# A change to a kernel

A Trainium2 kernel in raw Bass. Each change is traced through the code before it is run; then its result is given, and at the end why.

## The inputs

From the reference program:

~~~python
D_MODEL = 1024
BATCH = 1
SEQ = 256
DEPTH = 1
SB_HEADS = 8
SB_HEAD_DIM = 64
SB_WIDTH = SB_HEADS * SB_HEAD_DIM
SB_BLOCK = 128
GLA_HEADS = 4
GLA_DK = 64
GLA_DV = 128
GLA_KW = GLA_HEADS * GLA_DK
GLA_VW = GLA_HEADS * GLA_DV
GLA_RANK = 16
GLA_TAU = 16.0
GLA_CHUNK = 64
D_FF = 2816
CONV_WIDTH = 3
EPS = 1e-6
IN_SIZES = (SB_WIDTH, SB_WIDTH, SB_WIDTH,
            GLA_KW, GLA_KW, GLA_VW, GLA_VW,
            GLA_RANK,
            D_MODEL, D_MODEL)
IN_TOTAL = sum(IN_SIZES)
D_POOL = D_MODEL // 2
POOL_WINDOWS = (2, 4, 8, 16)
N_POOL_GROUPS = len(POOL_WINDOWS)
POOL_GROUP_DIM = D_POOL // N_POOL_GROUPS
V_HEAD_DIM = 64
N_HEADS = (D_MODEL // 2) // V_HEAD_DIM
D_ATTN = N_HEADS * V_HEAD_DIM
D_MIX = D_POOL + D_ATTN
QK_NOPE_DIM = 64
QK_ROPE_DIM = 32
QK_DIM = QK_NOPE_DIM + QK_ROPE_DIM
Q_LORA_RANK = D_MODEL // 4
KV_LORA_RANK = D_MODEL // 8
ROPE_THETA = 10000.0
Q_BLOCK = 128
D_IN_PROJ = D_POOL + Q_LORA_RANK + KV_LORA_RANK + QK_ROPE_DIM
N_EXPERTS = 32
def setup_inputs(seed=0):
    out = dict(first_inputs(seed))
    for name, value in second_inputs(seed + 1).items():
        if name != "x":
            out[name + "_2"] = value
    return out
def setup_inputs(seed=0):
    import zlib
    import numpy as np
    out = dict(_drawn_inputs(seed))
    spreads = {}
    factors = {'b_gate': 2.955, 'conv_b': 3.005, 'b_gate_up_2': 8.0, 'b_down_2': 8.0, 'b_router_2': 3.091}
    for name, (base, spread) in spreads.items():
        noise = np.random.default_rng([zlib.crc32(name.encode()), seed]).standard_normal(out[name].shape)
        drawn = base * np.exp(spread * noise) if base else spread * noise
        out[name] = __import__('jax').numpy.asarray(drawn.astype(out[name].dtype))
    for name, factor in factors.items():
        out[name] = (out[name] * factor).astype(out[name].dtype)
    return out
~~~

## The kernel

This version passes the check below. Parts that the changes do not touch are left out, as marked.

~~~python
from contextlib import ExitStack
import numpy as np
import concourse.bass as bass
from concourse import mybir
from concourse.alu_op_type import AluOpType as ALU
F32 = mybir.dt.float32
F32R = mybir.dt.float32r
I32 = mybir.dt.int32
U32 = mybir.dt.uint32
ACT = mybir.ActivationFunctionType
X = mybir.AxisListType.X
P = 128
T = 256
NB = T // P
D = 1024
KT = D // P
EPS = 1e-6
SB_H, SB_D = 8, 64
GLA_H, GLA_DK, GLA_DV, CH = 4, 64, 128, 64
KW, VW, RANK = 256, 512, 16
# ... lines 21 to 29 left out
SLOTS = 64
OVER = (T * TOPK) // (SLOTS + 1)
JOBS = E + OVER + 1
RING = 6
CW = 2048
GU, DN = 8, 4
# ... lines 36 to 42 stand in the diff
             b_gate=25)
ROWS_A, ROWS_B = 128, 41
RESULTS = (
    [("vec", "dve")] + [(f"xT{b}{h}", "dve") for h in range(2) for b in range(2)] + [("vecb", "dve")]
# ... lines 47 to 50 left out
    + [(f"c{h}", "dve") for h in range(4)] + [(f"gate{n}", "act") for n in range(4)]
    + [(f"c{h}", "dve") for h in range(4, 8)] + [("kend", "act"), ("att0", "act"), ("att1", "act"), ("o0", "dve")]
    + [("gate4", "act"), ("gate5", "act"), ("ds0", "dve"), ("ds1", "dve"), ("o1", "dve"), ("gate6", "act"),
       ("gate7", "act"), ("og0", "act"), ("og1", "act"), ("ogt0", "dve"), ("ogt1", "dve")]
    + [(f"y{n}", "dve") for n in range(8)] + [("wo00", "dve"), ("wo01", "dve"), ("wo10", "dve")]
    + [("hT00", "dve"), ("hT10", "dve"), ("wo11", "dve"), ("hT01", "dve"), ("hT11", "dve"), ("rb1", "dve")]
# ... lines 57 to 71 left out
class Results:
    def __init__(self, order, s, banks, first=0):
        self.at = {name: n for n, (name, _) in enumerate(order)}
# ... lines 75 to 77 left out
    def filled(self, name):
        return self.s.filled, self.at[name] + 1
    def drained(self, name):
        n = self.at[name]
        who = self.order[n][1]
        return drained_sem(self.s, who), sum(w == who for _, w in self.order[: n + 1])
# ... lines 84 to 100 left out
def front_chunks(w):
    def cols(m, c0, n, k0=0, kt=4):
# ... lines 103 to 112 left out
    for c, n, user in ((512, 416, "lat1"), (0, 512, "u1")):
        second += [(cols(w["w_in_2"], c, n, 4 * h), (4, n), user) for h in range(2)]
    second.append((cols(w["w_q_b_2"], 0, 768, 0, 2), (2, 768), "qq11"))
    second.append((w["w_kv_b_2"].rearrange("p (o n) -> p o n", o=1), (1, 1024), "kv11"))
    second.append((w["w_pool_2"].rearrange("g c d -> c g d"), (4, 128), "pm1"))
    for h in range(2):
        second += [(cols(w["w_out_2"], 512 * n, 512, 4 * h), (4, 512), f"p{'pa'[h]}{n}1") for n in range(2)]
# ... lines 120 to 132 left out
def load_vectors(g, queue, table, places, landed):
    for name, r0 in places.items():
        m = g.w["vectors"][name]
        n = int(np.prod(m.shape)) // P
        queue.dma_start(table[r0:r0 + n, :], m.rearrange("a (k p) -> (a k) p", p=P)).then_inc(landed, 16)
# ... lines 138 to 140 left out
        self.r1, self.r2 = Results(RESULTS, s, banks), Results(RESULTS2, Filled2(s), banks, first=6)
# ... lines 142 to 145 left out
def build(nc, w, out):
    with ExitStack() as ctx:
        s = Semaphores(lambda name: ctx.enter_context(nc.semaphore(name)))
        banks = [ctx.enter_context(nc.psum_tensor(f"bank{n}", [P, 512], F32)) for n in range(8)]
        def into(stack):
            def new(name, shape, dtype=F32):
                return stack.enter_context(nc.sbuf_tensor(name, [P, *shape], dtype))
            return new
        t = Buffers()
# ... lines 155 to 161 stand in the diff
        t.y_T = t.x_n[:].rearrange("p b (k n) -> p (b k) n", n=T)
        flat = t.sb_s[:].rearrange("p h n -> p (h n)")
        t.o_gla = flat[:, 0:1024].rearrange("p (b n) -> p b n", b=NB)
        t.o_n = flat[:, 1024:2048].rearrange("p (b n) -> p b n", b=NB)
        t.o_glaT = flat[:, 2048:3072].rearrange("p (k n) -> p k n", k=4)
# ... lines 167 to 193 left out
    before = g.n_moe // RING if slot < RING else 0
    return g.s.job_landed(slot), e * 16 + 16 * (before + 1)
def chunk(g, n, shape):
    k, m = shape
    return g.t.ring[:, n % RING, 0:k * m].rearrange("p (k m) -> p k m", k=k)
def split_used(g, n):
    return (g.s.w_used, n // 2 + 1) if n % 2 == 0 else g.r1.filled(g.first[n][2])
def split_parts(g, n):
    hi, lo = g.t.w_hi[:, n % HI, :], g.t.ring_r[:, n % RING, :]
    return hi.rearrange("p (k m) -> p k m", k=4), lo.rearrange("p (k m) -> p k m", k=4)
def sync_program(g, sp):
    s, w, t = g.s, g.w, g.t
    def load(n, src, shape):
        sp.dma_start(chunk(g, n, shape), src).then_inc(s.landed[n % RING], 16)
    load_vectors(g, sp, t.vec_a, VEC_A, s.vec_in)
    sp.wait_ge(s.x_in[0], 16)
    for n, (src, shape, _) in enumerate(g.first):
        if n == 3:
            sp.wait_ge(s.vec_b_in, 16 * (len(VEC_B) + 1))
        if n >= RING + SPLIT:
            sp.wait_ge(*g.r1.filled(g.first[n - RING][2]))
# ... lines 215 to 219 left out
    def load_ffn(i, kind, turns=0, i0=0):
# ... lines 221 to 226 left out
        sp.dma_start(dst, src).then_inc(s.landed[n % RING], 16)
    for i, kind in ((0, "a"), (0, "g"), (1, "a"), (0, "o"), (1, "g"), (2, "a")):
        n = ffn_chunk(g, kind, i)
        sp.wait_ge(*g.r1.filled(g.first[n - RING][2]))
# ... lines 231 to 246 left out
    for n, (src, shape, _) in enumerate(g.second):
# ... lines 248 to 250 left out
        else:
            sp.wait_ge(*g.r2.filled(g.second[n - RING][2]))
# ... lines 253 to 261 left out
    sp.wait_ge(*g.r2.filled("pm1"))
# ... lines 263 to 270 left out
    sp.wait_ge(*g.r2.filled("pp11"))
    load_gu(0, 1)
    sp.wait_ge(*g.r2.filled("av1"))
    load_stage(1, 0)
    sp.wait_ge(s.msq_ready, NORM_AT["mla"] + 1)
    sp.wait_ge(*g.r2.filled("pa11"))
# ... lines 277 to 327 left out
def gpsimd_program(g, pool):
# ... lines 329 to 362 left out
    pool.tensor_tensor(t.gain2[:], vec(t, "norm_end", 0, KT), vec(t, "attn_norm", 0, KT), ALU.mult).then_inc(s.gains, 1)
    pool.tensor_tensor(t.w_router[:], t.w_router[:], spread(vec(t, "ffn_norm", 0, KT), E), ALU.mult).then_inc(s.gains, 1)
# ... lines 365 to 374 left out
    def ffn_lo(i, i0):
# ... lines 376 to 379 left out
        pool.tensor_tensor(t.ff_lo[:, 1, :], t.ring[:, slot, :], t.ff_hi[:, slot, :].bitcast(F32),
                           ALU.subtract).then_inc(s.ff_lo_pool, 1)
    ffn_lo(0, 0)
    rsqrt("ffn")
    for h in range(2):
        pool.wait_ge(s.h_rounded, 2 * h + 2)
        pool.tensor_tensor(h_part(t.h_lo, 1, h), h_part(t.h_nT, 1, h), h_part(t.h_hi, 1, h).bitcast(F32),
                           ALU.subtract).then_inc(s.h_split_pool, 1)
# ... lines 388 to 393 left out
    mean, r1 = t.rstd[:, k, 0:NB], t.rstd[:, k1, 0:NB]
# ... lines 395 to 431 left out
    pool.tensor_tensor(t.diff[:], t.diff[:], t.u_pad[:, :, 16:], ALU.subtract).then_inc(s.diff_ready, 1)
    rsqrt("pool")
    for c in range(2):
        slot = slot_use(g.n_second + 9 + c)[0]
        pool.wait_ge(s.pa_rounded, c + 1)
        pool.tensor_tensor(t.ring_r[:, slot, :], t.ring[:, slot, :], t.pa_hi[:, c, :].bitcast(F32),
                           ALU.subtract).then_inc(s.pa_split, 1)
# ... lines 439 to 441 left out
    with pool.Fori(0, STAGED - 1) as m:
        last = pool.value_load(t.job_last[0:1, bass.ds(m, 1)], min_val=0, max_val=E + OVER - 1)
        for pair in range(AHEAD):
# ... lines 445 to 447 left out
            for q in range(4):
                cols = slice(1024 * q, 1024 * q + 1024)
                ins = pool.tensor_copy(pair_slot(g, pair)[:, cols], t.stage[:, pair, cols])
# ... lines 451 to 455 left out
def scalar_program(g, act):
    s, t, w, r1, r2 = g.s, g.t, g.w, g.r1, g.r2
# ... lines 458 to 467 left out
    act.dma_start(t.vec_c[0:PAIRS, :], w["vectors"]["ffn_norm"].rearrange("a (k n) -> (a k) n", k=PAIRS)).then_inc(
# ... lines 469 to 472 left out
    act.dma_start(t.w_ga[:], w["w_in"][:, OFF_GA:OFF_GA + RANK].rearrange("(k p) n -> p k n", p=P)).then_inc(
        s.small_in, 16)
    act.dma_start(t.w_alpha[0:RANK, :], w["w_alpha_up"]).then_inc(s.small_in, 16)
# ... lines 476 to 478 left out
    def take(r, name, dst, src, scale=1.0, fn=ACT.Copy):
        act.wait_ge(*r.filled(name))
        act.activation(dst, src, fn, scale=scale).then_inc(r.drained(name)[0], 1)
    def pair(r, name):
        return r.bank(name)[:].rearrange("p (k n) -> p k n", k=2)
    def w_hi(n):
# ... lines 485 to 490 stand in the diff
    for n in range(2):
        take(r1, f"sbq{n}", t.sb_q[:, 2 * n:2 * n + 2, :], pair(r1, f"sbq{n}"), scale=SB_D ** -0.5)
    w_hi(4)
# ... lines 494 to 496 left out
    w_hi(5)
    for n in range(2):
        take(r1, f"sbk{n}", t.sb_k[:, 2 * n:2 * n + 2, :], pair(r1, f"sbk{n}"))
    w_hi(6)
    act.wait_ge(s.small_in, 16 * 5)
    act.wait_ge(*r1.drained("vecb"))
    act.activation(t.w_ga_hl[:, 0], t.w_ga[:], ACT.Copy).then_inc(s.w_ga_rounded, 1)
    w_hi(7)
    w_hi(8)
# ... lines 506 to 509 left out
    for half in range(2):
# ... lines 511 to 513 left out
        hs = slice(4 * half, 4 * half + 4)
        log_term(t.sb_l[:, hs, :], t.z[:, hs, :], s.sb_log)
        for n in ((9, 10), (11, 12, 13))[half]:
            w_hi(n)
    for n in range(2):
        take(r1, f"gr{n}", t.gr[:, 2 * n:2 * n + 2, :], pair(r1, f"gr{n}"))
    w_hi(14)
    act.wait_ge(*r1.drained("al"))
    log_term(t.al_l[:], t.a_pre[:], s.al_log)
    def weights_of_half(half):
        hs = slice(4 * half, 4 * half + 4)
        act.wait_ge(s.sb_arg, half + 1)
        act.activation(t.sb_l[:, hs, :], t.z[:, hs, :], ACT.Exp).then_inc(s.sb_w, 1)
    def gate(n):
        act.wait_ge(*r1.filled(f"gate{n}"))
        if n >= 4:
            for i in range(2):
                ins = act.activation(t.gates[:, 2 * n + i, :], pair(r1, f"gate{n}")[:, i, :], ACT.Sigmoid,
                                     bias=vec(t, "b_gate", 2 * n + i))
                if i == 0:
                    step(ins)
            ins.then_inc(s.drained_act, 1)
            return
        for i in range(2):
            ins = act.activation(t.gates[:, 2 * n + i, :], pair(r1, f"gate{n}")[:, i, :], ACT.Identity,
                                 bias=vec(t, "b_gate", 2 * n + i))
            if i == 0:
                step(ins)
        ins.then_inc(s.drained_act, 1)
    weights_of_half(0)
    w_hi(15)
# ... lines 545 to 548 left out
    for n in range(2):
        gate(n)
    w_hi(16)
    w_hi(17)
    for n in range(2, 4):
        gate(n)
    w_hi(18)
    weights_of_half(1)
    take(r1, "kend", t.k_end[:], r1.bank("kend")[:].rearrange("p (b n) -> p b n", b=NB))
    for n in range(2):
        act.wait_ge(*r1.filled(f"att{n}"))
        for q in range(2):
            rows = slice(CH * q, CH * q + CH)
            ins = act.activation(t.att[rows, 4 * n:4 * n + 4, rows],
                                 r1.bank(f"att{n}")[rows].rearrange("p (k n) -> p k n", k=4)[:, :, rows], ACT.Copy)
            if q == 0:
                step(ins)
        ins.then_inc(s.drained_act, 1)
    act.preload_act_table(ACT.Sigmoid)
    act.wait_ge(*r1.drained("gr1"))
# ... lines 569 to 579 stand in the diff
        act.activation(t.a_pad[:, q, :, 2:], g.banks[4 + q][:].rearrange("p (k n) -> p k n", k=2),
                       ACT.Copy).then_inc(s.ff_pad, 1)
    def gelu(i, q):
        act.wait_ge(s.ff_conv, i + 1)
        act.activation(t.ff_ge[:, q], t.ff_c[:, q], ACT.Gelu_apprx_tanh).then_inc(s.ff_gelu, 1)
    def ffn_hi(kind, turns, i0):
        n = ffn_chunk(g, kind, i0)
        act.wait_ge(s.landed[n % RING], turns * 16 + 16 * (n // RING + 1))
        act.activation(t.ff_hi[:, n % RING, :], t.ring[:, n % RING, :], ACT.Copy).then_inc(s.ff_hi_done, 1)
    def ffn_step(i, q, turns, i0):
# ... lines 590 to 593 left out
        ffn_hi("o", turns, i0)
        if i0 + 1 < FF_STEPS:
            ffn_hi("g", turns, i0 + 1)
        act.wait_ge(s.ff_prod, i + 1)
# ... lines 598 to 604 stand in the diff
    act.preload_act_table(ACT.Gelu_apprx_tanh)
    for h in range(2):
        for b in range(NB):
            act.wait_ge(s.h_normed, 2 * h + b + 1)
            act.activation(h_part(t.h_hi, b, h), h_part(t.h_nT, b, h), ACT.Copy).then_inc(s.h_rounded, 1)
# ... lines 610 to 625 left out
    act.wait_ge(*r2.filled("nT11"))
    act.wait_ge(s.h_gained, NB)
    for b in range(NB):
        act.activation(t.h[:, b, :], t.x_n[:, b, :], ACT.Copy,
# ... lines 630 to 634 left out
    for b in range(NB):
        for n in range(2):
            src = r2.bank(f"kv{b}{n}")[:].rearrange("p (h x) -> p h x", h=4)
            hs = slice(4 * n, 4 * n + 4)
            act.wait_ge(*r2.filled(f"kv{b}{n}"))
            step(act.activation(t.k_tok[:, b, hs, 0:NOPE], src[:, :, 0:NOPE], ACT.Copy))
            act.activation(t.v_tok[:, b, hs, :], src[:, :, NOPE:], ACT.Copy).then_inc(r2.drained("kv00")[0], 1)
# ... lines 642 to 644 left out
    for n in range(2):
        act.wait_ge(*r2.filled(f"pm{n}"))
# ... lines 647 to 668 left out
    for c in range(2):
        slot, value = slot_use(g.n_second + 9 + c)
        act.wait_ge(s.landed[slot], value)
        act.activation(t.pa_hi[:, c, :], t.ring[:, slot, :], ACT.Copy).then_inc(s.pa_rounded, 1)
# ... lines 673 to 675 left out
    act.activation(t.bias_hl[:], t.bias_raw[:], ACT.Copy).then_inc(s.bias_hi, 1)
# ... lines 677 to 689 left out
    act.activation(t.pos_T[0:E, :], g.banks[4][0:E, 0:T], ACT.Copy).then_inc(s.pos_T_ready, 1)
    def y_high(m, o):
# ... lines 692 to 694 left out
        act.activation(t.y_hi[:], g.banks[4][:], ACT.Copy, scale=t.slot_gate[:, 0:1]).then_inc(s.y_hi_ready, 1)
    def mix(m, o):
        act.wait_ge(s.weights_turned, nth(m, o, 1, 1))
        act.wait_ge(s.combined, nth(m, o, 2, 2))
        act.activation(t.spread[:], g.banks[5][:, 0:T], ACT.Copy).then_inc(s.mix_ready, 1)
        act.activation(t.slot_gate[:], g.banks[5][:, T:T + 1], ACT.Copy).then_inc(s.mix_ready, 1)
    def sigmoid(m, o):
# ... lines 702 to 704 left out
        act.activation(t.sig[:], t.gate, ACT.Sigmoid, scale=SWIGLU_ALPHA).then_inc(s.sig_ready, 1)
    def turned_act(m, o):
        act.wait_ge(s.act_turned, nth(m, o, 1, 1))
        for q in range(2):
            act.activation(t.act_T[:, 2 * q:2 * q + 2, :],
                           g.banks[7][:, 256 * q:256 * q + 256].rearrange("p (k n) -> p k n", k=2),
                           ACT.Copy).then_inc(s.act_T_ready, 1)
# ... lines 712 to 732 left out
    act.activation(t.h[:, 0, :], t.bias_raw[:], ACT.Copy, scale=t.rstd[:, NORM_AT["end2"], 0:1]).then_inc(
# ... lines 734 to 739 left out
def vector_program(g, dve):
    s, t, w, r1, r2 = g.s, g.t, g.w, g.r1, g.r2
# ... lines 742 to 753 left out
    def finish_mean(name, widths):
        k, m = NORM_AT[name], len(widths)
        for n in sorted(set(widths)):
            cols = [i for i, x in enumerate(widths) if x == n]
# ... lines 758 to 766 left out
    def out_of(r, name):
        dve.wait_ge(*r.filled(name))
# ... lines 769 to 772 left out
    bank, done = out_of(r1, "vec")
# ... lines 774 to 779 left out
        bank, done = out_of(r1, f"{prefix}{b}{h}")
        dve.tensor_tensor(dst[:, 4 * h:4 * h + 4, b * P:(b + 1) * P], bank[:].rearrange("p (k n) -> p k n", k=4),
                          spread(vec(t, gain, 4 * h, 4), P), ALU.mult).then_inc(done, 1)
    def split_lo(n):
        dve.wait_ge(s.w_rounded, n + 1)
        dve.tensor_tensor(t.ring_r[:, n % RING, :], t.ring[:, n % RING, :], t.w_hi[:, n % HI, :].bitcast(F32),
                          ALU.subtract).then_inc(s.w_split, 1)
# ... lines 787 to 793 left out
    for h in range(2):
# ... lines 795 to 799 left out
        dve.tensor_tensor(t.x_lo[:, ks, :], x_whole[:, ks, :], t.x_hi[:, ks, :].bitcast(F32),
                          ALU.subtract).then_inc(s.x_split, 1)
    split_lo(1)
    bank, done = out_of(r1, "vecb")
# ... lines 804 to 819 left out
        part = float(np.float32(two_pi if bits == 30 else np.floor(two_pi * 2.0 ** bits) / 2.0 ** bits))
        parts.append(part)
        two_pi -= part
    for part in parts:
# ... lines 824 to 836 left out
    dve.tensor_tensor(t.w_ga_hl[:, 1], t.w_ga[:], t.w_ga_hl[:, 0].bitcast(F32), ALU.subtract).then_inc(s.w_ga_split, 1)
    split_lo(7)
    for b in range(NB):
        bank, done = out_of(r1, f"sbv{b}")
        dve.tensor_copy(t.sb_v[:, b, :], bank[:]).then_inc(done, 1)
    def two(r, name):
        bank, done = out_of(r, name)
# ... lines 844 to 852 left out
    def arguments_of(half):
        for h in range(4 * half, 4 * half + 4):
            bank, done = out_of(r1, f"c{h}")
            dve.tensor_tensor(t.z[:, h, :], t.z[:, h, :], bank[:, 0:384], ALU.subtract).then_inc(done, 1)
# ... lines 857 to 865 left out
    bank, done = two(r1, "gq")
    dve.tensor_scalar(t.g_q[:], bank, GLA_DK ** -0.5, None, ALU.mult).then_inc(done, 1)
    bank, done = two(r1, "gk")
# ... lines 869 to 873 left out
        bank, done = out_of(r1, f"gv{b}")
        dve.tensor_copy(t.g_v[:, b, :], bank[:]).then_inc(done, 1)
    split_lo(12)
    bank, done = out_of(r1, "ga")
    dve.tensor_copy(t.ga_T[0:RANK, :], bank[0:RANK, 0:T]).then_inc(done, 1)
    split_lo(13)
    bank, done = two(r1, "al")
# ... lines 881 to 890 left out
    for k in range(2):
        by_chunk = t.cum[:, k, :].rearrange("p (c n) -> p c n", n=CH)
        ends = t.cum[:, k, CH - 1:T:CH]
        ins = dve.tensor_tensor(t.dec_e[:, k, :].rearrange("p (c n) -> p c n", n=CH), by_chunk, spread(ends, CH),
                                ALU.subtract)
# ... lines 896 to 898 left out
    split_lo(15)
# ... lines 900 to 905 left out
    for n in (16, 17, 18):
        split_lo(n)
    arguments_of(1)
    def sb_out(n):
        bank, done = two(r1, f"o{n}")
        dve.tensor_copy(t.o_sb[:, 2 * n:2 * n + 2, :], bank).then_inc(done, 1)
# ... lines 912 to 916 left out
    split_lo(19)
    for c in range(3):
# ... lines 919 to 922 left out
        for h in range(GLA_H):
            rows, k = slice(GLA_DK * (h % 2), GLA_DK * (h % 2) + GLA_DK), h // 2
# ... lines 925 to 932 left out
            if (c, h) in ((1, 3), (2, 3)):
                ins.then_inc(s.drained_dve, 1)
                dve.wait_ge(s.drained_dve, r1.drained(f"ds{c - 1}")[1])
# ... lines 936 to 941 stand in the diff
    step(dve.tensor_tensor(t.o_n, t.o_gla, t.o_gla, ALU.mult))
    step(dve.tensor_reduce(t.msq[:, NORM_AT["gla"], 0:8], on_heads, X, ALU.add))
    finish_mean("gla", [GLA_DV] * 8)
# ... lines 945 to 947 left out
    dve.tensor_tensor(on_heads, o_heads, spread(t.rstd[:, NORM_AT["gla"], 0:8], GLA_DV),
                      ALU.mult).then_inc(s.o_n_ready, 1)
    for n in range(2):
# ... lines 951 to 956 stand in the diff
        if f >= 2:
# ... lines 958 to 965 stand in the diff
        bank, done = out_of(r1, f"wo{n}{b}")
        cols = slice(512 * n, 512 * n + 512)
        dve.tensor_tensor(t.h[:, b, cols], t.h[:, b, cols], bank[:], ALU.add).then_inc(done, 1)
    def ffn_lo(kind, i, i0):
        slot = ffn_chunk(g, kind, i0) % RING
        dve.wait_ge(s.ff_hi_done, ffn_made(kind, i)[0])
        if i0 > 0:
# ... lines 973 to 981 stand in the diff
    add_mixed(1, 1)
    dve.wait_ge(*r1.drained("wo11"))
    mean_squares_with_act("ffn")
    for b in range(NB):
        turned("hT", t.h_nT, "norm_ffn", b, 1)
    have_rstd("ffn")
    for b in range(NB):
        dve.tensor_scalar(t.h_diag[:, b, :], t.ident[:], rstd("ffn", b), None, ALU.mult).then_inc(s.h_diag_ready, 1)
    dve.wait_ge(*r1.drained("hT11"))
    scale, done = out_of(r1, "rb1")
    for h in range(2):
# ... lines 993 to 997 left out
        dve.tensor_tensor(h_part(t.h_lo, 0, h), h_part(t.h_nT, 0, h), h_part(t.h_hi, 0, h).bitcast(F32),
                          ALU.subtract).then_inc(s.h_split, 1)
    conv_b = VEC_A["conv_b"]
    def ffn(i, q, i0):
# ... lines 1002 to 1023 left out
        dve.tensor_tensor(t.u_lo[:, q], t.ff_u[:, q], t.u_hi[:, q].bitcast(F32), ALU.subtract).then_inc(s.ff_u, 1)
# ... lines 1025 to 1031 left out
    def add_rows(b, n):
        cols = slice(512 * n, 512 * n + 512)
        dve.tensor_tensor(t.h[:, b, cols], t.h[:, b, cols], g.banks[2 * b + n][:], ALU.add).then_inc(s.rows_added, 1)
    def turned_rows(b, h):
        bank, done = out_of(r2, f"nT{b}{h}")
# ... lines 1037 to 1062 left out
    bank, done = out_of(r2, "rb")
# ... lines 1064 to 1091 left out
        bank, done = two(r2, f"u{n}")
        dve.tensor_tensor(t.u_pad[:, 2 * n:2 * n + 2, 16:], bank,
                          t.token_scale[:].unsqueeze(1).to_broadcast([P, 2, T]), ALU.mult).then_inc(done, 1)
    bank, done = two(r2, "qlT")
    dve.tensor_tensor(t.ql_T[:], bank, spread(vec(t, "g_q_a", 0, 2), T), ALU.mult).then_inc(done, 1)
    bank, done = out_of(r2, "kvT")
# ... lines 1098 to 1110 left out
        bank, done = two(r2, f"qT{n}")
# ... lines 1112 to 1114 left out
        bank, done = out_of(r2, f"s{h}")
# ... lines 1116 to 1123 left out
    bank, done = out_of(r2, "pss")
# ... lines 1125 to 1130 left out
    def add_out(name, norm, n, b):
        cols = slice(512 * n, 512 * n + 512)
        bank, done = out_of(r2, f"{name}{n}{b}")
# ... lines 1134 to 1141 left out
        bank, done = out_of(r2, f"av{b}")
# ... lines 1143 to 1146 left out
        bank, done = out_of(r2, f"yt{b}")
# ... lines 1148 to 1150 left out
        bank, done = out_of(r2, f"yt{b}")
# ... lines 1152 to 1162 left out
    for n in range(2):
        for b in range(NB):
            add_out("pa", "mla", n, b)
            if n == 0:
                dve.wait_ge(s.bias_hi, 1)
                rows = slice(64 * b + 32, 64 * b + 64)
                dve.tensor_tensor(t.bias_hl[rows, :], t.bias_raw[rows, :], t.bias_hl[rows, :].bitcast(F32),
                                  ALU.subtract).then_inc(s.bias_ready, 1)
# ... lines 1171 to 1176 left out
        bank, done = out_of(r2, f"lg{b}")
# ... lines 1178 to 1184 left out
    dve.tensor_tensor(t.top_e[:], t.top[:, :, 0:TOPK], spread(t.top[:, :, 0], TOPK),
                      ALU.subtract).then_inc(s.top_ready, 1)
# ... lines 1187 to 1192 left out
    bank, done = out_of(r2, "rk")
# ... lines 1194 to 1203 left out
    def weights(pos, gate):
        for b in range(NB):
            dve.tensor_scalar(t.mix_in[:, b, :], t.iota_s[:], pos(b), None, ALU.is_equal).then_inc(s.mix_in_ready, 1)
        dve.tensor_copy(t.gate_col[:], gate).then_inc(s.mix_in_ready, 1)
# ... lines 1208 to 1244 left out
    dve.scalar_tensor_tensor(out=t.block[0:E, :], in0=t.iota_f[0:E, :], scalar=t.span[0:E, 0:1], in1=t.job_sel[0:E, :],
                             op0=ALU.subtract, op1=ALU.mult).then_inc(s.sel_ready, 1)
# ... lines 1247 to 1258 left out
    def y_low(m, o):
        dve.wait_ge(s.y_hi_ready, nth(m, o, 1, 1))
        dve.scalar_tensor_tensor(out=t.y_lo[:], in0=g.banks[4][:], scalar=t.slot_gate[:, 0:1], in1=t.y_hi[:].bitcast(F32),
                                 op0=ALU.mult, op1=ALU.subtract).then_inc(s.y_ready_moe, 1)
# ... lines 1263 to 1273 left out
    def add_combined(m, o, b):
        dve.wait_ge(s.added, nth(m, o, 4, 4))
        dve.wait_ge(s.combined, nth(m, o, 2, b + 3))
        for c in range(2):
            cols = slice(512 * c, 512 * c + 512)
            dve.tensor_tensor(t.h[:, b, cols], t.h[:, b, cols], g.banks[2 + c][:], ALU.add).then_inc(s.added, 1)
    def swiglu(m, o):
        own = Steps(dve, s.job_dve_step, nth(m, o, JOB_DVE_STEPS, 0))
        dve.wait_ge(s.gu_full, nth(m, o, 2, 1))
        dve.tensor_scalar(t.gate, g.banks[0][:], SWIGLU_LIMIT, None, ALU.min).then_inc(s.gate_ready, 1)
# ... lines 1284 to 1302 left out
    def add_base(m, q):
        b, cols = q // 2, slice(512 * (q % 2), 512 * (q % 2) + 512)
        dve.wait_ge(s.base_made, q + 1)
        dve.wait_ge(s.added, nth(m, 0, 4, 4 + 2 * (q % 3)))
        dve.tensor_tensor(t.h[:, b, cols], t.h[:, b, cols], g.banks[6][:], ALU.add).then_inc(s.base_added, 1)
# ... lines 1308 to 1332 left out
    for b in range(NB):
        dve.wait_ge(s.combined, nth(more, 1, 2, b + 3))
        for c in range(2):
            cols = slice(512 * c, 512 * c + 512)
# ... lines 1337 to 1340 left out
    half = slice(512, D)
# ... lines 1342 to 1351 left out
def tensor_program(g, pe):
    s, t, r1, r2, banks = g.s, g.t, g.r1, g.r2, g.banks
    def open_bank(r, name):
        room = r.room(name)
        if room is not None:
            pe.wait_ge(*room)
        return r.bank(name)
    def landed(n):
        slot, value = slot_use(n)
        pe.wait_ge(s.landed[slot], value)
    def halves(n, m):
        return [chunk(g, n + k // 4, (4, m))[:, k % 4, :] for k in range(KT)]
    def turn_quarter(r, name, src, b, h):
        bank = open_bank(r, f"{name}{b}{h}")
# ... lines 1366 to 1368 left out
        ins.then_inc(r.s.filled, 1)
    def project_T(r, names, weights, src, f0=0, ready=None):
        for i, name in enumerate(names):
# ... lines 1372 to 1379 left out
            ins.then_inc(r.s.filled, 1)
    def project(r, name, b, weights, src, c0, n, ready=None):
        bank = open_bank(r, name)
        for k, wk in enumerate(weights):
            if ready is not None:
                ready(k)
            ins = pe.matmul(bank[:, 0:n], src[:, k, b * P:(b + 1) * P], wk[:, c0:c0 + n], start=(k == 0),
                            stop=(k == len(weights) - 1))
        ins.then_inc(r.s.filled, 1)
# ... lines 1389 to 1394 left out
    bank = open_bank(r1, "vec")
    pe.transpose(bank[:, 0:ROWS_A], t.vec_a[0:ROWS_A, :], t.ident[0:ROWS_A, 0:ROWS_A]).then_inc(s.filled, 1)
# ... lines 1397 to 1402 left out
    bank = open_bank(r1, "vecb")
# ... lines 1404 to 1406 left out
    pe.transpose(bank[:, 0:ROWS_B], t.vec_b[0:ROWS_B, :], t.ident[0:ROWS_B, 0:ROWS_B]).then_inc(s.filled, 1)
    def w_in(n):
        landed(n)
        landed(n + 1)
        return halves(n, 512)
    WHOLE = ((0, 0), (0, 1), (0, 2), (1, 0), (1, 1), (1, 2))
    def split_inputs(n, half, part):
        if part == 0:
            pe.wait_ge(s.w_rounded, n + half + 1)
        if part == 2:
            pe.wait_ge(s.w_split, n + half + 1)
        hi, lo = split_parts(g, n + half)
        return (hi, hi, lo)[part], (t.x_hi, t.x_lo, t.x_hi)[part]
    def split_T(names, n, order=WHOLE, ready=None):
        into = [open_bank(r1, name) for name in names]
        for half, part in order:
            if ready is not None:
                ready(half, part)
            wt, xt = split_inputs(n, half, part)
            for f in range(4):
# ... lines 1427 to 1430 left out
                if (half, part) == (1, 2) and f % 2 == 1:
                    ins.then_inc(s.filled, 1)
            if (half, part) == ([x for x in order if x[0] == 0][-1]):
                ins.then_inc(s.w_used, 1)
    def split_rows(names, n):
        into = [open_bank(r1, name) for name in names]
        for half, part in WHOLE:
            wt, xt = split_inputs(n, half, part)
            for b in range(NB):
                for k in range(4):
                    ins = pe.matmul(into[b][:], xt[:, 4 * half + k, b * P:(b + 1) * P], wt[:, k, :],
                                    start=((half, part) == (0, 0) and k == 0), stop=((half, part) == (1, 2) and k == 3),
                                    skip_group_check=True)
                if (half, part) == (1, 2):
                    ins.then_inc(s.filled, 1)
            if (half, part) == (0, 2):
                ins.then_inc(s.w_used, 1)
    def x_ready(half, part):
        pe.wait_ge(s.x_split if part == 1 else s.x_rounded, half + 1 if part == 1 else 2 * half + 2)
    def w_in(n):
        landed(n)
        landed(n + 1)
        return halves(n, 512)
# ... lines 1454 to 1456 left out
    def head_scores(h):
        bank = open_bank(r1, f"z{h}")
# ... lines 1459 to 1461 left out
        pe.matmul(bank[:, T:T + P], k[:, P:], q[:, P:], start=True, stop=True).then_inc(s.filled, 1)
# ... lines 1463 to 1471 left out
    bank = open_bank(r1, "ga")
    for part in range(3):
# ... lines 1474 to 1476 left out
    ins.then_inc(s.filled, 1)
# ... lines 1478 to 1480 left out
    def key_sums(h):
        pe.wait_ge(s.sb_soft, h + 1)
        bank = open_bank(r1, f"c{h}")
# ... lines 1484 to 1486 left out
        pe.matmul(bank[:, T:T + P], t.tri[:], sp[:, T:], start=True, stop=True).then_inc(s.filled, 1)
    def sb_outputs(n):
        pe.wait_ge(s.sb_w, n + 1)
        bank = open_bank(r1, f"o{n}")
        for h in range(4 * n, 4 * n + 4):
            rows, c0 = slice(SB_D * (h % 2), SB_D * (h % 2) + SB_D), T * (h // 2 % 2)
            v, wt = t.sb_v[:, :, SB_D * h:SB_D * (h + 1)], t.sb_l[:, h, :]
            pe.matmul(bank[rows, c0:c0 + T], v[:, 0, :], wt[:, 0:T], start=True, stop=False)
            ins = pe.matmul(bank[rows, c0 + P:c0 + T], v[:, 1, :], wt[:, T:], start=False, stop=True)
        ins.then_inc(s.filled, 1)
# ... lines 1497 to 1503 left out
    bank = open_bank(r1, "kend")
# ... lines 1505 to 1508 left out
    ins.then_inc(s.filled, 1)
    def gla_rows(h):
        return slice(GLA_DK * (h % 2), GLA_DK * (h % 2) + GLA_DK)
    def chunk_rows(c):
        return slice(CH * (c % 2), CH * (c % 2) + CH)
    for n in range(2):
        bank = open_bank(r1, f"att{n}")
        for m, (h, b) in enumerate((h, b) for h in (n, n + 2) for b in range(NB)):
            toks = slice(b * P, (b + 1) * P)
            ins = pe.matmul(bank[:, m * P:(m + 1) * P], t.dec_k[gla_rows(h), h // 2, toks],
                            t.dec_q[gla_rows(h), h // 2, toks], start=True, stop=True)
        ins.then_inc(s.filled, 1)
# ... lines 1521 to 1523 left out
    for n, cs in enumerate(((0, 2), (1,))):
        bank = open_bank(r1, f"ds{n}")
# ... lines 1526 to 1531 left out
        ins.then_inc(s.filled, 1)
# ... lines 1533 to 1536 left out
    for b in range(NB):
        bank = open_bank(r1, f"og{b}")
        for k in range(2):
            for h in (2 * k, 2 * k + 1):
                ins = pe.matmul(bank[:, GLA_DV * h:GLA_DV * (h + 1)], t.att[:, 4 * (h % 2) + 2 * k + b, :],
                                t.g_v[:, b, GLA_DV * h:GLA_DV * (h + 1)], start=(h == 0), stop=False,
                                skip_group_check=True)
            for c in (2 * b, 2 * b + 1):
                if c > 0:
                    ins = pe.matmul(bank[chunk_rows(c), 2 * GLA_DV * k:2 * GLA_DV * (k + 1)],
                                    t.dec_q[:, k, CH * c:CH * c + CH],
                                    t.state[:, k, c - 1].rearrange("p h n -> p (h n)"), start=False, stop=(c % 2 == 1),
                                    skip_group_check=True)
# ... lines 1550 to 1564 stand in the diff
        bank = open_bank(r1, f"ogt{n}")
        for h in (2 * n, 2 * n + 1):
            for b in range(NB):
# ... lines 1568 to 1592 stand in the diff
    awake(9, 0)
    pe.wait_ge(s.h_diag_ready, NB)
    bank = open_bank(r1, "rb1")
    for b in range(NB):
        ins = pe.matmul(bank[:, b * P:(b + 1) * P], t.ones[:], t.h_diag[:, b, :], start=True, stop=True)
    ins.then_inc(s.filled, 1)
# ... lines 1599 to 1602 left out
    def ffn_parts(kind, i, i0):
        slot = ffn_chunk(g, kind, i0) % RING
        pe.wait_ge(s.ff_lo_pool if kind == "g" else s.ff_lo_dve, ffn_made(kind, i)[1])
        kt = 2 if kind == "o" else KT
        return (t.ff_hi[:, slot, :].rearrange("p (k m) -> p k m", k=kt),
                t.ff_lo[:, "ago".index(kind), :].rearrange("p (k m) -> p k m", k=kt))
    def ffn_in(kind, i, i0, bank, done):
        w_hi, w_lo = ffn_parts(kind, i, i0)
        for f in range(2):
            for k in range(KT):
# ... lines 1613 to 1615 left out
                for part, (wt, ht) in enumerate(((w_hi, t.h_hi), (w_hi, t.h_lo), (w_lo, t.h_hi))):
                    ins = pe.matmul(bank[:, f * T:(f + 1) * T], wt[:, k, f * P:(f + 1) * P], ht[:, k, :],
                                    start=(k == 0 and part == 0), stop=(k == KT - 1 and part == 2))
        ins.then_inc(done, 1)
    def ffn_out(i, i0, q, end=False):
        w_hi, w_lo = ffn_parts("o", i, i0)
        pe.wait_ge(s.ff_u, i + 1)
        for b in range(NB):
            for c in range(2):
                for k in range(2):
                    for part, (ut, wt) in enumerate(((t.u_hi, w_hi), (t.u_hi, w_lo), (t.u_lo, w_hi))):
                        last = end and k == 1 and part == 2
                        ins = pe.matmul(banks[2 * b + c][:], ut[:, q, k, b * P:(b + 1) * P],
                                        wt[:, k, 512 * c:512 * c + 512], start=False, stop=last,
                                        skip_group_check=not last)
# ... lines 1631 to 1655 left out
    bank = open_bank(r2, "rb")
    for b in range(NB):
        ins = pe.matmul(bank[:, b * P:(b + 1) * P], t.ones[:], t.diag[:, b, :], start=True, stop=True)
# ... lines 1659 to 1663 left out
    bank = open_bank(r2, "qlT")
# ... lines 1665 to 1668 left out
    bank = open_bank(r2, "kvT")
    for b in range(NB):
        ins = pe.transpose(bank[:, b * P:(b + 1) * P], t.lat_n[:, b, QL:QL + KVL], t.ident[:])
# ... lines 1672 to 1684 left out
    def bias(m, o):
# ... lines 1686 to 1690 left out
        for c in range(2):
            for n in range(2):
                rows, cols = slice(SLOTS * n, SLOTS * n + SLOTS), slice(512 * c, 512 * c + 512)
                sel = t.bias_sel[rows, SLOTS * (1 - c):SLOTS * (1 - c) + 2 * SLOTS]
                ins = pe.matmul(banks[n][:], sel, t.bias_hl[rows, cols], start=(c == 0), stop=False,
                                skip_group_check=True)
# ... lines 1697 to 1717 left out
        bank = open_bank(r2, f"pm{m}")
# ... lines 1719 to 1725 left out
        bank = open_bank(r2, f"s{h}")
# ... lines 1727 to 1729 left out
    bank = open_bank(r2, "pss")
# ... lines 1731 to 1735 left out
    def project_out(name, src, c, b):
        at = n + 7 + 2 * "pa".index(name[1]) + c
        landed(at)
        wt = chunk(g, at, (4, 512))
# ... lines 1740 to 1746 left out
        bank = open_bank(r2, f"pt{h}")
# ... lines 1748 to 1752 left out
        bank = open_bank(r2, f"av{b}")
# ... lines 1754 to 1761 left out
        bank = open_bank(r2, f"yt{b}")
# ... lines 1763 to 1765 left out
    def attended_out(c, b):
        bank, slot = open_bank(r2, f"pa{c}{b}"), slot_use(n + 9 + c)[0]
# ... lines 1768 to 1771 left out
        w_hi, w_lo = ([m[:, 512 * k:512 * k + 512] for k in range(4)] for m in (t.pa_hi[:, c, :], t.ring_r[:, slot, :]))
# ... lines 1773 to 1775 left out
        pe.wait_ge(*r2.drained(f"yt{b}"))
# ... lines 1777 to 1787 left out
        bank = open_bank(r2, f"lg{b}") if h == 0 else r2.bank(f"lg{b}")
# ... lines 1789 to 1804 left out
    bank = open_bank(r2, "rk")
# ... lines 1806 to 1809 left out
        ins = pe.matmul(banks[5][0:E, 0:1], t.mask[:, b, :], t.ones[:, 0:1], start=(b == 0), stop=(b == 1))
# ... lines 1811 to 1814 left out
        ins = pe.transpose(banks[4][0:E, b * P:(b + 1) * P], t.pos_e[:, b, :], t.ident[:])
# ... lines 1816 to 1873 left out
        for part in (t.y_hi, t.y_lo):
# ... lines 1875 to 1920 left out
        ins = pe.matmul(banks[5][:, n:n + 1], sums[0:E, :], t.over[0:E, :], start=True, stop=True)
    ins.then_inc(s.starts_made, 1)
    gate_up(None, 0, 0, 0)
    bank = open_bank(r2, "gT")
# ... lines 1925 to 1930 left out
        ins = pe.transpose(bank[0:E, b * P:(b + 1) * P], t.gate_e[:, b, :], t.ident[:])
# ... lines 1932 to 1935 left out
    for b in range(NB):
        toks, pos, gate = (slice(c0, c0 + n) for c0, n in ((b * P, P), (b * JOBS, JOBS), (128 + b * JOBS, JOBS)))
        pe.matmul(banks[4][:, pos], t.pos_T[0:E, toks], t.job_sel[0:E, :], start=True, stop=False)
        pe.matmul(banks[4][:, pos], t.back[0:E, :], t.block[0:E, :], start=False, stop=True)
        ins = pe.matmul(banks[4][:, gate], t.gate_T[0:E, toks], t.job_sel[0:E, :], start=True, stop=True)
# ... lines 1941 to 1982 left out
class Semaphores:
    def __init__(self, new):
        self.filled = new("filled")
# ... lines 1986 to 2017 left out
        self.w_rounded = new("w_rounded")
        self.w_split = new("w_split")
        self.w_used = new("w_used")
# ... lines 2021 to 2030 left out
        self.al_log = new("al_log")
        self.gla_cum = new("gla_cum")
        self.gla_exp = new("gla_exp")
# ... lines 2034 to 2040 stand in the diff
        self.ff_zero = new("ff_zero")
        self.ff_a = new("ff_a")
        self.ff_g = new("ff_g")
# ... lines 2044 to 2116 left out
        self.landed = [new(f"landed{n}") for n in range(RING)]
# ... lines 2118 to 2120 left out
class Filled2:
    def __init__(self, s):
        self.filled, self.drained_act, self.drained_dve = s.filled2, s.drained_act2, s.drained_dve2
class Buffers:
    def rounded(self, new):
        self.ring_r = new("ring_r", [RING, CW], F32R)
        self.x_lo = new("x_lo", [KT, T], F32R)
    def persistent(self, new):
# ... lines 2129 to 2133 left out
        self.before = new("before", [P])
# ... lines 2135 to 2139 left out
        self.w_router = new("w_router", [KT, E])
# ... lines 2141 to 2154 left out
        self.gain2 = new("gain2", [KT])
        self.gain_x = new("gain_x", [KT])
# ... lines 2157 to 2159 left out
    def vectors(self, new):
        self.vec_a = new("vec_a", [P])
        self.vec_b = new("vec_b", [P])
        self.vec_c = new("vec_c", [2 * P])
# ... lines 2164 to 2169 stand in the diff
        self.turns = new("turns", [NB, HALF])
        self.turns_i = new("turns_i", [NB, HALF], I32)
# ... lines 2172 to 2183 stand in the diff
        self.g_q = new("g_q", [2, T])
        self.g_k = new("g_k", [2, T])
        self.g_v = new("g_v", [NB, VW])
# ... lines 2187 to 2195 left out
        self.k_end = new("k_end", [NB, KW])
        self.att = new("att", [8, P])
        self.state = new("state", [2, 3, 2, GLA_DV])
# ... lines 2199 to 2204 stand in the diff
        self.h_lo = new("h_lo", [KT, T], F32R)
        self.ff_hi = new("ff_hi", [RING, CW], F32R)
        self.ff_lo = new("ff_lo", [3, CW], F32R)
# ... lines 2208 to 2214 left out
    def attention(self, new):
        self.h_nT2 = new("h_nT2", [KT, T])
# ... lines 2217 to 2246 left out
        self.h_T = self.prob_T[:].rearrange("p h n -> p (h n)")[:, 0:KT * T].rearrange("p (k n) -> p k n", k=KT)
# ... lines 2248 to 2266 left out
    def last_out(self, new):
# ... lines 2268 to 2271 left out
    def experts(self, new):
# ... lines 2273 to 2277 left out
        self.gate, self.up = self.bias_raw[:, 0:512], self.bias_raw[:, 512:]
# ... lines 2279 to 2324 left out
~~~

## The check

Each version is built for the chip and then run in the instruction-level simulator with its race detector on. The run must end, and the outputs must be finite and agree with the reference within bounds. A version can fail by a data race, a semaphore race, a deadlock, NaN or inf, wrong values, a read of memory that it has not written, or a refusal by the build. The simulator fills memory that was never written with NaN and refuses most reads of bytes that still belong to an earlier tile. The race detector takes semaphore waits and drains, with what follows from them, as order. Queue order serves between TensorE's matmuls and transposes, except in the row-tile case below; on another engine it does not order a compute instruction's write after an earlier compute instruction's read, whatever the distance. It also counts as data races, when nothing orders them, two engines on one PSUM bank and 32-partition quadrant, reads included; two matmuls from different row tiles of one tiling mode into one bank and quadrant; and two Pool instructions in which different Q7 cores both read or both write the same 16 partitions, the cores being counted from each operand's start partition. A wait on an engine's compute instruction covers its earlier compute instructions. Most reads of SBUF or PSUM bytes last written under another tensor's name are refused, padding included.

## Change 1, to the kernel above

~~~diff
--- before.py
+++ after.py
@@ -36,7 +36,7 @@
 PAIRS = GU // 2
 AHEAD = PAIRS - 1
 STAGED = E - 6
-SPLIT = 20
+SPLIT = 28
 HI = 3
 VEC_A = dict(norm_mix=0, norm_ffn=8, attn_norm=16, ffn_norm=24, conv_w=32, conv_b=98, norm_end=120)
 VEC_B = dict(b_alpha=0, gla_g=2, b_pool=6, pool_scale=10, g_q_a=14, g_kv_a=16, g_out_pool=17, g_out_attn=21,
@@ -155,7 +155,7 @@
         with ExitStack() as stack:
             t.rounded(into(stack))
         t.persistent(into(ctx))
-        for phase in (t.vectors, t.mixer, t.ffn, t.attention, t.last_out, t.experts):
+        for phase in (t.vectors, t.mixer, t.branches, t.ffn, t.attention, t.last_out, t.experts):
             with ExitStack() as stack:
                 phase(into(stack))
         t.h_n = t.x_n
@@ -485,6 +485,7 @@
         act.wait_ge(s.landed[slot_use(n)[0]], slot_use(n)[1])
         if n >= HI:
             act.wait_ge(*split_used(g, n - HI))
+            act.wait_ge(s.w_split, n - HI + 1)
         act.activation(t.w_hi[:, n % HI, :], t.ring[:, n % RING, :], ACT.Copy).then_inc(s.w_rounded, 1)
     for n in range(4):
         w_hi(n)
@@ -569,11 +570,41 @@
     act.activation(t.gr_e[:], t.gr[:], ACT.Sigmoid).then_inc(s.gr_sig, 1)
     act.wait_ge(*r1.drained("gate3"))
     act.activation(t.gates[:, 0:KT], t.gates[:, 0:KT], ACT.Sigmoid).then_inc(s.gate_sig, 1)
+    def o_high(n):
+        pair_of = slice(2 * n, 2 * n + 2)
+        act.wait_ge(*r1.drained(f"o{n}"))
+        act.activation(t.o_hi[:, pair_of, :], t.o_sb[:, pair_of, :], ACT.Copy).then_inc(s.o_rounded, 1)
+    def gla_high(n):
+        pair_of = slice(2 * n, 2 * n + 2)
+        act.wait_ge(*r1.drained(f"ogt{n}"))
+        act.activation(t.gla_hi[:, pair_of, :], t.o_glaT[:, pair_of, :], ACT.Copy).then_inc(s.o_rounded, 1)
+    def y_turned_high(f):
+        act.wait_ge(s.y_ready, f + 1)
+        act.activation(t.y_hi_T[:, f, :], t.y_T[:, f, :], ACT.Copy).then_inc(s.y_rounded, 1)
     w_hi(19)
-    for n in range(4, 8):
-        gate(n)
+    gate(4)
+    gate(5)
+    w_hi(20)
+    o_high(0)
+    o_high(1)
+    w_hi(21)
+    gate(6)
+    gate(7)
+    w_hi(22)
     for b in range(NB):
         take(r1, f"og{b}", t.o_gla[:, b, :], r1.bank(f"og{b}")[:])
+    w_hi(23)
+    for n in range(2):
+        gla_high(n)
+    for f in range(3):
+        y_turned_high(f)
+    w_hi(24)
+    y_turned_high(3)
+    w_hi(25)
+    for f in range(4, KT):
+        y_turned_high(f)
+    w_hi(26)
+    w_hi(27)
     def pad(i, q):
         act.wait_ge(s.ff_a, i + 1)
         act.wait_ge(s.ff_conv, i - 1 if not isinstance(i, int) else max(i - 1, 0))
@@ -598,7 +629,6 @@
         if i0 > 1:
             act.wait_ge(s.ff_o, i - 1)
         act.activation(t.u_hi[:, q], t.ff_u[:, q], ACT.Copy).then_inc(s.u_hi_done, 1)
-    act.wait_ge(s.y_ready, KT)
     ffn_hi("a", 0, 0)
     ffn_hi("g", 0, 0)
     square("ffn", *r1.drained("wo10"), scratch=t.ff_u[:].rearrange("p q k n -> p (q k n)"))
@@ -936,6 +966,14 @@
             else:
                 step(ins)
     sb_out(1)
+    split_lo(20)
+    for n in range(2):
+        pair_of = slice(2 * n, 2 * n + 2)
+        dve.wait_ge(s.o_rounded, n + 1)
+        dve.tensor_tensor(t.o_lo[:, pair_of, :], t.o_sb[:, pair_of, :], t.o_hi[:, pair_of, :].bitcast(F32),
+                          ALU.subtract).then_inc(s.o_split, 1)
+    split_lo(21)
+    split_lo(22)
     dve.wait_ge(*r1.drained("og1"))
     o_heads = t.o_gla.rearrange("p b (h n) -> p (b h) n", h=GLA_H)
     on_heads = t.o_n.rearrange("p b (h n) -> p (b h) n", h=GLA_H)
@@ -951,6 +989,16 @@
         bank, done = two(r1, f"ogt{n}")
         pair = slice(2 * n, 2 * n + 2)
         dve.tensor_tensor(t.o_glaT[:, pair, :], bank, t.gr[:, pair, :], ALU.mult).then_inc(done, 1)
+    for n in range(2):
+        pair_of = slice(2 * n, 2 * n + 2)
+        dve.wait_ge(s.o_rounded, n + 3)
+        dve.tensor_tensor(t.gla_lo[:, pair_of, :], t.o_glaT[:, pair_of, :], t.gla_hi[:, pair_of, :].bitcast(F32),
+                          ALU.subtract).then_inc(s.o_split, 1)
+    split_lo(23)
+    def y_low(f):
+        dve.wait_ge(s.y_rounded, f + 1)
+        dve.tensor_tensor(t.y_lo_T[:, f, :], t.y_T[:, f, :], t.y_hi_T[:, f, :].bitcast(F32),
+                          ALU.subtract).then_inc(s.y_split, 1)
     for f in range(KT):
         bank, done = two(r1, f"y{f}")
         y_a, y_b = t.gr_e[:, 2 * (f % 2), :], t.gr_e[:, 2 * (f % 2) + 1, :]
@@ -958,8 +1006,13 @@
             dve.wait_ge(s.y_ready, f - 1)
         step(dve.tensor_tensor(y_a, bank[:, 0, :], t.gates[:, f, :], ALU.mult))
         dve.tensor_tensor(y_b, bank[:, 1, :], t.gates[:, KT + f, :], ALU.mult).then_inc(done, 1)
+        if f >= 1:
+            y_low(f - 1)
         dve.wait_ge(*r1.drained(f"y{f}"))
         dve.tensor_tensor(t.y_T[:, f, :], y_a, y_b, ALU.add).then_inc(s.y_ready, 1)
+    split_lo(24)
+    y_low(KT - 1)
+    split_lo(25)
     step(dve.memset(t.a_pad[:, 0], 0.0))
     dve.memset(t.a_pad[:, 1], 0.0).then_inc(s.ff_zero, 1)
     def add_mixed(n, b):
@@ -973,9 +1026,11 @@
             dve.wait_ge(s.ff_a if kind == "a" else s.ff_o, i)
         dve.tensor_tensor(t.ff_lo[:, "ago".index(kind), :], t.ring[:, slot, :], t.ff_hi[:, slot, :].bitcast(F32),
                           ALU.subtract).then_inc(s.ff_lo_dve, 1)
+    split_lo(26)
+    split_lo(27)
     add_mixed(0, 0)
+    add_mixed(0, 1)
     ffn_lo("a", 0, 0)
-    add_mixed(0, 1)
     add_mixed(1, 0)
     for b in range(NB):
         turned("hT", t.h_nT, "norm_ffn", b, 0)
@@ -1550,15 +1605,23 @@
         ins.then_inc(s.filled, 1)
     def branch(f, q):
         n = 20 + 2 * (f // 4) + q
-        landed(n)
+        x_hi, x_lo = ((t.o_hi, t.o_lo), (t.gla_hi, t.gla_lo))[q]
+        w_hi, w_lo = split_parts(g, n)
         bank = open_bank(r1, f"y{f}") if q == 0 else r1.bank(f"y{f}")
-        for k in range(4):
-            ins = pe.matmul(bank[:, q * T:(q + 1) * T], chunk(g, n, (4, 512))[:, k, P * (f % 4):P * (f % 4) + P],
-                            (t.o_sb, t.o_glaT)[q][:, k, :], start=(k == 0), stop=(k == 3))
+        cols = slice(P * (f % 4), P * (f % 4) + P)
+        for part, (wt, xt) in enumerate(((w_hi, x_hi), (w_lo, x_hi), (w_hi, x_lo))):
+            if f == 0 and part != 1:
+                pe.wait_ge(s.o_rounded if part == 0 else s.o_split, 2 * q + 2)
+            if f % 4 == 0 and part < 2:
+                pe.wait_ge(s.w_rounded if part == 0 else s.w_split, n + 1)
+            for k in range(4):
+                ins = pe.matmul(bank[:, q * T:(q + 1) * T], wt[:, k, cols], xt[:, k, :],
+                                start=(part == 0 and k == 0), stop=(part == 2 and k == 3))
         if q == 1:
             ins.then_inc(s.filled, 1)
-    pe.wait_ge(*r1.drained("o1"))
-    for f in range(4):
+        elif f % 4 == 3:
+            ins.then_inc(s.w_used, 1)
+    for f in range(6):
         branch(f, 0)
     pe.wait_ge(s.o_n_ready, 1)
     for n in range(2):
@@ -1568,25 +1631,37 @@
                 c0 = (h % 2) * T + b * P
                 ins = pe.transpose(bank[:, c0:c0 + P], t.o_n[:, b, GLA_DV * h:GLA_DV * (h + 1)], t.ident[:])
         ins.then_inc(s.filled, 1)
-    branch(4, 0)
-    pe.wait_ge(*r1.drained("ogt1"))
-    for f in range(4):
+    for f in (6, 7):
+        branch(f, 0)
+    for f in range(KT):
         branch(f, 1)
-    branch(4, 1)
-    for f in range(5, KT):
-        for q in range(2):
-            branch(f, q)
-    def y_ready(k):
-        pe.wait_ge(s.y_ready, k + 1)
-    wo = w_in(24)
-    for b in range(NB):
-        project(r1, f"wo0{b}", b, wo, t.y_T, 0, 512, ready=y_ready)
-    wo = w_in(26)
-    project(r1, "wo10", 0, wo, t.y_T, 0, 512)
+    def mixed_out(col, blocks, n):
+        into = [open_bank(r1, f"wo{col}{b}") for b in blocks]
+        for half, part in ((0, 0), (0, 1), (1, 0), (1, 1), (0, 2), (1, 2)):
+            w_hi, w_lo = split_parts(g, n + half)
+            wt, yt = ((w_hi, t.y_hi_T), (w_hi, t.y_lo_T), (w_lo, t.y_hi_T))[part]
+            if part == 0:
+                pe.wait_ge(s.w_rounded, n + half + 1)
+                pe.wait_ge(s.y_rounded, 4 * half + 4)
+            elif part == 1:
+                pe.wait_ge(s.y_split, 4 * half + 4)
+            else:
+                pe.wait_ge(s.w_split, n + half + 1)
+            for bank, b in zip(into, blocks):
+                for k in range(4):
+                    ins = pe.matmul(bank[:], yt[:, 4 * half + k, b * P:(b + 1) * P], wt[:, k, :],
+                                    start=((half, part) == (0, 0) and k == 0), stop=((half, part) == (1, 2) and k == 3),
+                                    skip_group_check=True)
+                if (half, part) == (1, 2):
+                    ins.then_inc(s.filled, 1)
+            if col == 0 and (half, part) == (0, 1):
+                ins.then_inc(s.w_used, 1)
+    mixed_out(0, (0, 1), 24)
+    mixed_out(1, (0,), 26)
     for b in range(NB):
         pe.wait_ge(*r1.drained(f"wo0{b}"))
         turn_quarter(r1, "hT", t.h, b, 0)
-    project(r1, "wo11", 1, wo, t.y_T, 0, 512)
+    mixed_out(1, (1,), 26)
     for b in range(NB):
         pe.wait_ge(*r1.drained(f"wo1{b}"))
         turn_quarter(r1, "hT", t.h, b, 1)
@@ -2034,7 +2109,11 @@
         self.gla_dec = new("gla_dec")
         self.att_masked = new("att_masked")
         self.o_n_ready = new("o_n_ready")
+        self.o_rounded = new("o_rounded")
+        self.o_split = new("o_split")
         self.y_ready = new("y_ready")
+        self.y_rounded = new("y_rounded")
+        self.y_split = new("y_split")
         self.ya_rounded = new("ya_rounded")
         self.pa_rounded = new("pa_rounded")
         self.pa_split = new("pa_split")
@@ -2164,6 +2243,12 @@
     def mixer(self, new):
         self.w_ga_hl = new("w_ga_hl", [2, KT, RANK], F32R)
         self.ga_T = new("ga_T", [T])
+        self.x_hi = new("x_hi", [KT, T], F32R)
+        self.sb_q = new("sb_q", [4, T])
+        self.sb_k = new("sb_k", [4, T])
+        self.sb_v = new("sb_v", [NB, 512])
+        self.z = new("z", [SB_H, 384])
+        self.sb_l = new("sb_l", [SB_H, 384])
         self.tri = new("tri", [P])
         self.pos_i = new("pos_i", [NB], I32)
         self.pos_f = new("pos_f", [NB])
@@ -2172,12 +2257,6 @@
         self.ang = new("ang", [2, NB, HALF])
         self.w_ga = new("w_ga", [KT, RANK])
         self.w_alpha = new("w_alpha", [KW])
-        self.x_hi = new("x_hi", [KT, T], F32R)
-        self.sb_q = new("sb_q", [4, T])
-        self.sb_k = new("sb_k", [4, T])
-        self.sb_v = new("sb_v", [NB, 512])
-        self.z = new("z", [SB_H, 384])
-        self.sb_l = new("sb_l", [SB_H, 384])
         self.sb_s = new("sb_s", [SB_H, 384])
         self.sb_keep = new("sb_keep", [384])
         self.sb_cap = new("sb_cap", [384])
@@ -2199,6 +2278,17 @@
         self.gates = new("gates", [16, T])
         self.o_sb = new("o_sb", [4, T])
         self.w_hi = new("w_hi", [HI, CW], F32R)
+    def branches(self, new):
+        new("before_gla_lo", [2, KT * RANK])
+        new("before_gla_lo2", [T])
+        self.gla_lo = new("gla_lo", [4, T], F32R)
+        new("before_o_hi", [4, T])
+        self.o_hi = new("o_hi", [4, T], F32R)
+        self.o_lo = new("o_lo", [4, T], F32R)
+        self.gla_hi = new("gla_hi", [4, T], F32R)
+        new("before_y_hi", [2, T])
+        self.y_hi_T = new("y_hi_T", [KT, T], F32R)
+        self.y_lo_T = new("y_lo_T", [KT, T], F32R)
     def ffn(self, new):
         self.h_nT = new("h_nT", [KT, T])
         self.h_hi = new("h_hi", [KT, T], F32R)
~~~

### Trace

1. The diff, in order.
 - `SPLIT` 20→28: chunks 20..27 join the split path (`w_hi` % 3, `ring_r` % 6).
 - A `branches` phase at the same base as `mixer` and `ffn`.
 - `w_hi(n)` also waits `w_split >= n-2`.
 - ACT: `w_hi(20..27)`, `o_high`, `gla_high`, `y_turned_high`; the `y_ready` wait is removed.
 - DVE: `split_lo(20..27)`, `o_lo`, `gla_lo`, `y_low`; `ffn_lo("a")` moves behind `add_mixed(0, 1)`.
 - PE: three-part `branch`, new branch order, `mixed_out` for `project`.
 - Four semaphores: `o_rounded`, `o_split`, `y_rounded`, `y_split`.
 - `x_hi`..`sb_l` move ahead of `tri`.

2. Layout. Mixer bytes per partition: `w_ga_hl` 0-1024, `ga_T` to 2048, `x_hi` to 10240, `sb_q` to 14336, `sb_k` to 18432, `sb_v` to 22528, `z` to 34816, `sb_l` to 47104, then `tri`. Branches: pads 1024+1024, `gla_lo` 2048-6144, pad to 10240, `o_hi` to 14336, `o_lo` to 18432, `gla_hi` to 22528, pad to 24576, `y_hi_T` to 32768, `y_lo_T` to 40960. So `gla_lo` lies on `x_hi`, `o_hi` on `sb_q`, `o_lo` on `sb_k`, `gla_hi` on `sb_v`, and the y pair on `z` and `sb_l`. The moved block only trades places with the small tables; `sb_s` keeps its offset. The phase is shorter than mixer, so no space grows.

3. Are old readers done before the overlays are written? `o_high(0)` waits `drained("o0")`, which follows PE's `filled` for o0, behind every `z` score that reads `sb_q` and `sb_k`. `gla_hi` follows ogt, behind `sb_outputs` reading `sb_v`. `gla_lo` follows `drained("og1")`, behind gate7, the last `x_hi` matmul. `y_lo_T` follows o1, whose matmuls read `sb_l`; DVE's own reads of `z` reach PE through `sb_arg`, ACT and `sb_w`. The Trainium skill says matmuls start and complete in program order, so a PE count covers earlier reads. Closed.

4. Does ffn overwrite the new operands early? `h_nT` is 0-8192, `h_hi` to 16384, `h_lo` to 24576, `ff_hi` 24576-73728. Early `ff_hi` writes are chunks 28 and 29, slots 4 and 5: 57344-73728. `y_hi_T` and `y_lo_T` are slots 0 and 1, used by chunks 30 and 31. Between the first two `ffn_hi` calls and any other printed one, ACT runs the `h_hi` loop, waiting `h_normed` up to 4, behind hT11 and so behind PE's wo11. `h_nT` lands on `gla_lo`, whose reads precede wo. Slot 4 covers `o_glaT`; its ACT read and DVE read both precede `y_ready` 8, which `y_turned_high(7)` waits for. That wait also replaces the removed `act.wait_ge(s.y_ready, KT)`.

5. Could `square("ffn")`, whose scratch is `ff_u`, strike `w_hi` while wo11 still reads it? `w_hi` is the last mixer buffer, behind 16 KiB of `gates`; `ff_u` is in lines left out. Nothing printed puts them together, and no verdict can rest on it.

6. Counts of `w_used`. Chunks 0..19 give 10. `branch(3, 0)` gives 11 (chunk 20), `branch(7, 0)` gives 12 (chunk 22), `mixed_out(0)` at (0,1) gives 13 (chunk 24). `split_used` asks n//2+1: 11, 12, 13. The 13 comes before (0,2), the low part. Is this early? Its printed user is `w_hi(27)`, overwriting slot 27%3=0, where chunk 24's high half stood; both high uses, parts 0 and 1 of both blocks, are finished. DVE's own read of that slot is covered by the new `w_split >= 25`. Chunk 30, which reloads that ring slot, waits `filled(first[24])`, after (1,2) for either wo0 name. Closed.

7. `ring_r` reuse, period 6. `split_lo(26)` replaces chunk 20: `w_rounded` 27 came after `split_used(23)`, a y result behind all of branch 20. `split_lo(27)` replaces chunk 21: `w_rounded` 28 follows `w_used` 13, behind every branch. `split_lo(24)` replaces 18, `split_lo(25)` 19: ACT already waited for gate7 at `w_hi(22)`. The load waits for chunks below 34 are partly left out; they name chunks 14..21 for loads 20..27.

8. Deadlock, ACT against PE and DVE. `w_hi(20)` needs chunk 17's result, gate5, filled before. `o_high(1)` needs `sb_out(1)`, behind ds and o1, which ACT has already fed. `w_hi(21)` needs `w_used` 10, PE's chunk 18, whose banks need att0 and att1 drained. `w_hi(22)` needs gate7. DVE meanwhile does `split_lo(20)`, `o_lo`, 21, 22, then waits og1, which ACT takes next. PE's `branch(0..5, 0)` needs `w_split` 23 and y4, y5 rooms, the banks of og0 and og1: available. `w_hi(23)` needs `w_used` 11: available.

9. Next: PE transposes ogt0/ogt1 after `o_n_ready`; DVE drains them; `gla_high` brings `o_rounded` to 3 and 4; DVE then `gla_lo`, `split_lo(23)`. `branch(6, 0)` and `(7, 0)` use the ogt banks after draining. Then `branch(f, 1)` fills y0..y7 without further rooms. ACT needs `y_ready` 3 before `w_hi(24)`: DVE at f=2 needs `y_rounded` 2, already given. At f=4, `y_low(3)` needs `y_rounded` 4, after `w_hi(24)`, which needs chunk 21's y result and `w_split` 22. No cycle. `w_hi(25)` asks 12. After f=7: `split_lo(24)`, `y_low(7)`, `split_lo(25)`, 26; `w_hi(27)` waits 13, needing `w_rounded` 25, `y_split` 4 and y0/y1 drained; DVE passed those before `split_lo(27)`. `add_mixed(0, 0)` comes after the splits wo00 needs.

10. `filled` order: `branch(f, 0)` does not increment it, so ogt0, ogt1, y0..y7 match RESULTS; wo00, wo01, wo10, hT00, hT10, wo11 match too. In y banks the q=1 start clears bits only, by the Trainium skill's PSUM page, and q=0 is already complete. `mixed_out` starts each bank once, at (0,0), k=0; its half-interleave stays one group per bank.

11. Operands: both matmul sides are F32R, written by ACT or DVE as F32R; subtractions read the high part through `bitcast(F32)`. The products are hi·hi, lo·hi, hi·lo, on all 8 k. `y_low` is redefined later in `vector_program`, after its use. `y_low(f-1)` reads `y_T[f-1]` after ACT's round of it. `ffn_lo("a")` moved later only waits on ACT's `ff_hi_done`; ACT by then needs nothing of it.

12. No printed line yields a race, a cycle or a missing term. The riskiest new access is `w_hi(27)` over chunk 24's high half after the early `w_used`; `(half, part) == (0, 1)` and `w_split >= 25` close it. The remaining doubt is hidden layout and load waits. The forecast is a pass.

Verdict before the run: it passes the check (chance of passing: 80 in 100).

### Result

The version passed the check. It also gave the right result on a Trainium2 chip.

## Why change 1 passed

A near version failed with a data race:

~~~text
RaceCondition: Single-core race (core 0)
WRITE(w_hi) without proper synchronization with prior op READ(w_hi) which is DVE instruction #168, but this WRITE is only synchronized with DVE instructions through #167.
Prior Instruction I-1686 : DVE TensorTensor wait:S[w_rounded]>=25 out=[dt.float32r@ring_r_set:[[12288, 128], [1, 2048]]] in=[dt.float32@ring_set:[[12288, 128], [1, 2048]], dt.float32@w_hi_set:[[6144, 128], [1, 2048]]] op=AluOpType.subtract  update:S[w_split]++1
[cut]
~~~

From that version to this one:

~~~diff
--- before.py
+++ after.py
@@ -486,4 +486,5 @@
         if n >= HI:
             act.wait_ge(*split_used(g, n - HI))
+            act.wait_ge(s.w_split, n - HI + 1)
         act.activation(t.w_hi[:, n % HI, :], t.ring[:, n % RING, :], ACT.Copy).then_inc(s.w_rounded, 1)
     for n in range(4):
~~~

The easiest place to break is the reuse of `w_hi` slot 0, where chunk 24's high half (24 % 3 = 0) is replaced by `w_hi(27)`. That write waits `split_used(g, 24)`, which is `w_used` 13. PE gives the 13th in `mixed_out(0, ...)` at `if col == 0 and (half, part) == (0, 1)`. That point follows waits on `w_rounded`, `y_rounded` and `y_split >= 4`, but precedes the first `w_split` wait, at (0, 2). So `w_used` 13 says PE has finished with the high half. It says nothing of DVE's `split_lo(24)`, which also reads that slot.

The near version lacks only `act.wait_ge(s.w_split, n - HI + 1)`. Its message names a WRITE of `w_hi` against DVE #168, the TensorTensor with `wait:S[w_rounded]>=25`, which is `split_lo(24)`. The write was ordered only through #167, likely the last `y_T` add: `y_turned_high(7)` waits its `y_ready` 8, and `split_lo(24)` comes next on DVE. With the line, `w_hi(27)` waits `w_split >= 25`, the increment of that very subtraction.

Earlier even chunks were covered by PE: `split_rows` raises `w_used` at (0, 2), after its `w_split` wait, and `branch` waits `w_split` at `f % 4 == 0`, before its `w_used`. The rule, that two engines' accesses to the same SBUF bytes, at least one of them a write, need an order from semaphore waits or drains, comes from the message and the check.

The trace in hindsight. Step 6 decided it: the early `w_used`, the writer `w_hi(27)` and the cover `w_split >= 25` are exactly what the near run confirms. Step 9's list for `w_used` 13 rightly holds no `w_split`.

Step 11 overstates: the products are "on all 8 k" only in `mixed_out`, 4 per half; `branch` runs `for k in range(4)` per side.

The byte offsets, the counts 11, 12, 13 and the `y_ready` chain recount correctly. Users of chunks 17, 19, 21 and 23 (steps 7 to 9), the place of `o_glaT` in slot 4 (step 4) and `ff_u` (step 5) rested on left-out lines. The pass settles that neither overlay nor `ff_u` gives a fault under the check, and that no deadlock arises; the chip's right result is a separate finding.

To carry over. When a semaphore that frees a buffer is raised earlier by one reader, check that every other engine reading the slot, here DVE's `split_lo`, is still covered by a wait of the next writer.
